# A change to a kernel

A Trainium2 kernel in Tile for eight cores. Each change is traced through the code before it is run; then its result is given, and at the end why.

## The inputs

From the reference program:

~~~python
D_MODEL = 1024
BATCH = 1
SEQ = 1024
DEPTH = 1
D_MIX = D_MODEL
ATTN_HEADS = 8
ATTN_HEAD_DIM = 64
ATTN_WIDTH = ATTN_HEADS * ATTN_HEAD_DIM
MLSTM_HEADS = 4
MLSTM_HEAD_DIM = 128
MLSTM_WIDTH = MLSTM_HEADS * MLSTM_HEAD_DIM
DILATED_PATTERNS = ((128, 1), (512, 4), (2048, 16))
ATTN_BLOCK = 128
ROPE_THETA = 500000.0
ROPE_DIM = ATTN_HEAD_DIM // 4
CONV_WIDTH = 4
MLSTM_CHUNK = 64
D_FF = 4 * D_MODEL
PLE_DIM = 256
RMS_EPS = 1e-6
IN_PROJ_WIDTH = 3 * ATTN_WIDTH + 4 * MLSTM_WIDTH + 2 * MLSTM_HEADS
kernel_name = "hymba_dilated_attn_mlstm_block"
_first_inputs = setup_float32
~~~

The reference program's inputs, by name, type and shape, before any split over the cores:

~~~text
x: bfloat16 [1, 1024, 1024]
p: bfloat16 [1, 1, 1024, 256]
norm_mix_g: bfloat16 [1, 1024]
w_in: bfloat16 [1, 1024, 3592]
conv_w: bfloat16 [1, 4, 1024]
conv_b: bfloat16 [1, 1024]
gate_b: bfloat16 [1, 8]
mlstm_norm_g: bfloat16 [1, 512]
w_out: bfloat16 [1, 1024, 1024]
norm_mlp_g: bfloat16 [1, 1024]
w_up: bfloat16 [1, 1024, 4096]
w_down: bfloat16 [1, 4096, 1024]
norm_ple_g: bfloat16 [1, 1024]
w_ple_gate: bfloat16 [1, 1024, 1024]
w_ple: bfloat16 [1, 256, 1024]
final_norm_g: bfloat16 [1024]
~~~

## The kernel

This version passes the check below. Parts that the changes do not touch are left out, as marked.

~~~python
import math
from contextlib import ExitStack
import numpy as np
import ml_dtypes
from concourse import bass, mybir
from concourse.kernels.custom_comms.operand import get_peer_info
from concourse.libnrt import PhysicalAddress, logical_to_physical_core_id
F32 = mybir.dt.float32
BF = mybir.dt.bfloat16
AF = mybir.ActivationFunctionType
OP = mybir.AluOpType
GROUPS = [list(range(8))]
ALL = ("core_a", "core_b", "hbm")
EPS = 1e-6
BIG = 30000.0
def input_shard_spec():
    return {
        "x": (None, ALL, None),
        "p": (None, None, ALL, None),
        "mlstm_norm_g": (None, ALL),
        "w_up": (None, None, "hbm"),
        "w_down": (None, "hbm", None),
    }
def _tables():
# ... lines 25 to 31 left out
    C = np.ones((128, 1024))
    S = np.zeros((128, 1024))
# ... lines 34 to 69 left out
def kernel(tc, ins, outs):
# ... lines 71 to 73 left out
    pid = nc.partition_id()
    def bc(ap, n):
        return ap.unsqueeze(len(ap.shape)).to_broadcast(list(ap.shape) + [n])
    def after(a, b):
        tc.add_manual_dep(a.ins, b.ins.name, mybir.DependencyInfo(mybir.DependencyClass.Sync, mybir.DependencyReason.DATA),
                          reason="queue depth")
    with (
        tc.sbuf_pool(name="p0", bufs=1, side="left") as p0,
        tc.sbuf_pool(name="wu", bufs=1, side="right") as wu,
        tc.psum_pool(name="pb", bufs=2) as pbig,
        tc.psum_pool(name="pm", bufs=4) as pmed,
        ExitStack() as stack,
    ):
        cur = []
        def T(shape, dt, name, tag=None):
            pool = p0 if name in P0 else cur[0]
            return pool.tile(shape, dt, name=name, tag=tag or name)
        pa_cm = tc.sbuf_pool(name="pa", bufs=1, side="left")
        cur.append(pa_cm.__enter__())
        wk_cm = tc.sbuf_pool(name="wk", bufs=2, side="left")
        wk = wk_cm.__enter__()
        bulk = []
        def load(dst, src, first=None):
            d = nc.sync.dma_start(out=dst, in_=src)
            if first is not None:
                after(d, first)
            if len(bulk) >= 3:
                after(d, bulk[-3])
            bulk.append(d)
        def pair_send(cc, sem, dst, src):
            for arm in tc.SwitchCoreId([mybir.EngineType.Pool], n=128):
                peer = PhysicalAddress.from_phys(logical_to_physical_core_id(arm.logical ^ 1))
                mask = get_peer_info(arm.pa, peer).peer_dma_mask
                cc.remote_dma(dst, src, remote_sem=sem, pid=peer.pnc, routing_id=peer.rid, dma_engine_mask=mask)
                cc.wait_inc(sem, bin(mask).count("1"), acquire=[dst])
        x_sb = T([128, 1024], BF, "x_sb")
        nc.sync.dma_start(out=x_sb[:], in_=ins["x"][0])
        gv = T([8, 128], BF, "gv")
        nc.sync.dma_start(out=gv[:], in_=ins["norm_mix_g"][0].rearrange("(k p) -> k p", p=128))
        tab = {}
        def table(n):
            h = tabs[n]
            tab[n] = T(list(h.shape), h.dtype, "t_" + n)
            return nc.sync.dma_start(out=tab[n][:], in_=h[:, :])
        table("early")
        w_in = ins["w_in"][0].rearrange("(k p) n -> p k n", p=128)
        wg = T([128, 8, 8], BF, "wg")
        nc.sync.dma_start(out=wg[:], in_=w_in[:, :, 3584:3592])
        wq = T([128, 8, 128], BF, "wq")
        wa = T([128, 8, 128], BF, "wa")
        wn = T([128, 8, 192], BF, "wn")
        o0 = 1536
        c64 = pid * 64
        c2 = pid // 2
        for dst, o in ((wq, o0), (wa, 0)):
            for a in range(2):
                nc.gpsimd.dma_start(out=dst[:, :, 64 * a : 64 * a + 64], in_=w_in[:, :, bass.ds(c64 + o + 512 * a, 64)])
        cw = T([4, 128], BF, "cw")
        cbr = T([1, 128], BF, "cbr")
        for a in range(2):
            nc.sync.dma_start(out=cw[:, 64 * a : 64 * a + 64], in_=ins["conv_w"][0][:, bass.ds(c64 + 512 * a, 64)])
            nc.sync.dma_start(out=cbr[:, 64 * a : 64 * a + 64], in_=ins["conv_b"][:, bass.ds(c64 + 512 * a, 64)])
        gb = T([128, 2], BF, "gb")
        nc.sync.dma_start(out=gb[:, 0:1], in_=ins["gate_b"][0, bass.ds(c2, 1)].partition_broadcast(128))
        nc.sync.dma_start(out=gb[:, 1:2], in_=ins["gate_b"][0, bass.ds(c2 + 4, 1)].partition_broadcast(128))
        ident = tab["early"][:, 0:128]
        ones = T([128, 128], F32, "ones")
        nc.vector.memset(ones[:], 1.0)
# ... lines 142 to 145 left out
        def rstd(dst, ss, n, k, name, m=1.0):
            ms = p0.tile([128, 4], F32, name=name)
            nc.vector.tensor_scalar(out=ms[:, 0:k], in0=ss, scalar1=m / n, scalar2=m * EPS, op0=OP.mult, op1=OP.add)
            nc.gpsimd.tensor_tensor(out=dst, in0=ms[:, 0:k], in1=mhalf[:, 0:k], op=OP.pow)
        man = {mybir.EngineType.PE, mybir.EngineType.Activation, mybir.EngineType.DVE}
        manual = tc.manual_schedule(engines=man)
        manual.__enter__()
        wz = T([128, 128], BF, "wz")
        nc.vector.memset(wz[:], 0.0)
        wps = pbig.tile([128, 1024], F32, name="b")
        def warm(n):
            for _ in range(n):
                nc.tensor.matmul(wps[:, 0:128], wz[:], wz[:], start=True, stop=True)
        warm(20)
        sqj = T([128, 1024], BF, "sqj")
        ss0 = T([128, 1], F32, "ss0")
        nc.scalar.activation(out=sqj[:], in_=x_sb[:], func=AF.Square, accum_out=ss0[:])
        gps = pmed.tile([128, 24], BF, name="m")
        nc.tensor.transpose(gps[:, 0:8], gv[:], ident[0:8, 0:8])
        gT = T([128, 8], F32, "gT")
        nc.vector.tensor_copy(out=gT[:], in_=gps[:, 0:8])
        ups = pmed.tile([128, 8, 128], BF, name="m")
        for k in range(8):
            nc.tensor.transpose(ups[:, k, :], x_sb[:, 128 * k : 128 * k + 128], ident)
        uo = T([128, 2, 4, 128], BF, "uo")
        nc.vector.tensor_tensor(out=uo[:, 0], in0=ups[:, 0:4, :], in1=bc(gT[:, 0:4], 128), op=OP.mult)
        for k in range(4):
            nc.scalar.mul(uo[:, 1, k, :], ups[:, 4 + k, :], gT[:, 4 + k : 5 + k])
# ... lines 174 to 177 left out
        wgf = T([128, 8, 8], F32, "wgf")
        nc.vector.tensor_tensor(out=wgf[:], in0=wg[:], in1=bc(gT[:], 8), op=OP.mult)
        wgh = T([128, 8, 2, 8], BF, "wgh")
        nc.vector.tensor_copy(out=wgh[:, :, 0, :], in_=wgf[:])
        nc.vector.tensor_tensor(out=wgh[:, :, 1, :], in0=wgf[:], in1=wgh[:, :, 0, :], op=OP.subtract)
        gap = pmed.tile([128, 16], F32, name="m")
        for k in range(8):
            nc.tensor.matmul(gap[:, 0:16], xT[:, k, :], wgh[:, k], start=(k == 0), stop=(k == 7))
        g16 = T([128, 16], F32, "g16")
        nc.vector.tensor_scalar_mul(g16[:], gap[:, 0:16], val[:, 0:1])
        nc.vector.tensor_tensor(out=val[:, 1:9], in0=g16[:, 0:8], in1=g16[:, 8:16], op=OP.add)
        hl = T([128, 2, 9], BF, "hl")
        nc.vector.tensor_copy(out=hl[:, 0, :], in_=val[:])
        nc.vector.tensor_tensor(out=hl[:, 1, :], in0=val[:], in1=hl[:, 0, :], op=OP.subtract)
        gx = T([128, 8, 3, 2], BF, "gx")
        nc.vector.tensor_copy(out=gx[:, :, 0, :], in_=hl[:, :, 0].unsqueeze(1).to_broadcast([128, 8, 2]))
        gx5 = gx[:].rearrange("p (h a) t l -> p h a t l", a=2)
        for a in range(2):
            for l in range(2):
                nc.vector.tensor_copy(out=gx5[:, :, a, 1:3, l], in_=hl[:, l, 1:9].rearrange("p (t h) -> p h t", t=2))
        warm(36)
        cps = pmed.tile([128, 8], BF, name="m")
        nc.tensor.transpose(cps[:, 0:4], cw[:], ident[0:4, 0:4])
        cwT = T([128, 4], F32, "cwT")
# ... lines 202 to 208 left out
        grx = T([128, 8, 6], BF, "grx")
        with tc.collective(replica_groups=GROUPS, alternate_barrier_sems=True, shared_outs=[uT[:], grx[:]], sems=3) as cc:
            incs, trig = [], []
            for h in range(2):
                incs.append(cc.remote_dma_broadcast_einops(uT[:, h], uo[:, h], remote_sem=cc.sems[h], repeat="R p k t -> S p R k t"))
            incs.append(cc.remote_dma_broadcast_einops(grx[:], gx[:].rearrange("p s t l -> p s (t l)"), remote_sem=cc.sems[2],
                                                       rearrange="R p S f -> S p R f"))
            got = []
            for h in range(2):
                got.append(cc.wait_inc(cc.sems[h], incs[h], acquire=[uT[:, h]]))
            got.append(cc.wait_inc(cc.sems[2], incs[2], acquire=[grx[:]]))
        after(table("f32s"), got[0])
        after(table("sel"), got[0])
# ... lines 222 to 231 left out
        w_out = wu.tile([128, 8, 1024], BF, name="w_out", tag="wog")
        for q in range(4):
            load(w_out[:, 2 * q : 2 * q + 2, :], ins["w_out"][0].rearrange("(k p) n -> p k n", p=128)[:, 2 * q : 2 * q + 2, :])
        gb3 = {}
        for n, src in (("g2b", "norm_mlp_g"), ("g3b", "norm_ple_g"), ("fg", None)):
            gb3[n] = T([128, 1024], BF, n)
            load(gb3[n][:], (ins[src][0] if src else ins["final_norm_g"][:]).partition_broadcast(128))
        w_up = []
        for q in range(4):
            w_up.append(wu.tile([128, 8, 512], BF, name=f"w_up{q}"))
            for h in range(2):
                load(w_up[q][:, 4 * h : 4 * h + 4, :],
                     ins["w_up"][0].rearrange("(k p) n -> p k n", p=128)[:, 4 * h : 4 * h + 4, 512 * q : 512 * q + 512])
        identf, tri = tab["f32s"][:, 0:128], tab["f32s"][:, 128:256]
        tps = [pbig.tile([128, 1024], F32, name="b") for _ in range(2)]
        def projT(w, ps, g):
            for h in range(2):
                for k in range(4):
                    nc.tensor.matmul(ps[:, 512 * h : 512 * h + 512], w[:, 4 * g + k, :], uT[:, g, 4 * h : 4 * h + 4, k, :],
                                     start=(g == 0 and k == 0), stop=(g == 1 and k == 3))
        projT(wq, tps[0], 0)
        projT(wa, tps[1], 0)
        v3 = T([128, 8, 3], F32, "v3")
        grx4 = grx[:].rearrange("p c (t l) -> p c t l", l=2)
        nc.vector.tensor_tensor(out=v3[:], in0=grx4[:, :, :, 0], in1=grx4[:, :, :, 1], op=OP.add)
        rt = v3[:, :, 0]
        rbc = T([128, 1024], F32, "rbc")
        for h in range(2):
            ps = pmed.tile([128, 512], F32, name="m")
            for i in range(4):
                c = 4 * h + i
                for l in range(2):
                    nc.tensor.matmul(ps[:, 128 * i : 128 * i + 128], grx[:, c, l : l + 1].to_broadcast([128, 128]), ident,
                                     start=(l == 0), stop=(l == 1))
            nc.scalar.copy(rbc[:, 512 * h : 512 * h + 512], ps[:])
        fi = T([128, 2, 8], F32, "fi")
        for a in (1, 0):
            nc.vector.tensor_scalar_add(fi[:, a, :], v3[:, :, 1 + a], gbf[:, a : a + 1])
        rh = T([128, 8], F32, "rh")
        nc.vector.tensor_scalar_mul(rh[:], rt, 0.5)
        ab = T([128, 8], F32, "ab")
        nc.scalar.activation(out=ab[:], in_=fi[:, 1, :], func=AF.Abs)
        nc.scalar.activation(out=ab[:], in_=ab[:], func=AF.Exp, scale=-1.0)
        nc.scalar.activation(out=ab[:], in_=ab[:], func=AF.Ln, bias=1.0)
        projT(wq, tps[0], 1)
        projT(wa, tps[1], 1)
        xq = T([128, 1028], BF, "xq")
        nc.vector.memset(xq[:, 0:4], 0.0)
        qkr = T([128, 1024], BF, "qkr")
        for h in range(2):
            sl = slice(512 * h, 512 * h + 512)
            nc.vector.tensor_tensor(out=xq[:, 4 + 512 * h : 516 + 512 * h], in0=tps[0][:, sl], in1=rbc[:, sl], op=OP.mult)
        lf = T([128, 8], F32, "lf")
        nc.vector.scalar_tensor_tensor(out=lf[:], in0=fi[:, 1, :], scalar=0.0, in1=ab[:], op0=OP.min, op1=OP.subtract)
        zero8 = T([128, 8], F32, "zero8")
        nc.gpsimd.memset(zero8[:], 0.0)
        th = T([128, 1024], F32, "th")
        qkT = T([128, 2, 1024], BF, "qkT")
        def conv(h):
            zc = pmed.tile([128, 512], F32, name="m")
            nc.tensor.matmul(zc[:], cbr[:], onesb[:], start=True, stop=False)
            for j in range(4):
                nc.tensor.matmul(zc[:], dg[:, j, :], xq[:, 512 * h + j + 1 : 512 * h + j + 513], start=False, stop=(j == 3))
            nc.scalar.activation(out=th[:, 512 * h : 512 * h + 512], in_=zc[:], func=AF.Tanh, scale=0.5)
            return zc
        def silu(h, zc):
            hs = slice(512 * h, 512 * h + 512)
            for a in range(2):
                sl = slice(64 * a, 64 * a + 64)
                nc.vector.scalar_tensor_tensor(out=qkT[0:64, a, hs], in0=th[sl, hs], scalar=1.0, in1=zc[sl, :],
                                               op0=OP.add, op1=OP.mult)
        V = T([128, 8, 129], BF, "V")
        nc.gpsimd.memset(V[:, :, 128:129], 1.0)
        og = T([128, 8, 64], F32, "og")
        def nat(b, dve):
            ps = pmed.tile([128, 2, 256], F32, name="m")
            for i in range(2):
                c = 2 * b + i
                for k in range(8):
                    nc.tensor.matmul(ps[:, i, 0:192], uT[:, k // 4, c, k % 4, :], wn[:, k, :], start=(k == 0), stop=(k == 7))
            for i in range(2):
                c = 2 * b + i
                nc.scalar.activation(out=og[:, c, :], in_=ps[:, i, 128:192], func=AF.Tanh, scale=rh[:, c : c + 1])
                if not dve:
                    nc.scalar.mul(V[:, c, 0:128], ps[:, i, 0:128], v3[:, c, 0:1])
            if dve:
                nc.vector.tensor_tensor(out=V[:, 2 * b : 2 * b + 2, 0:128], in0=ps[:, :, 0:128],
                                        in1=bc(v3[:, 2 * b : 2 * b + 2, 0], 128), op=OP.mult)
        zc0 = conv(0)
        zc1 = conv(1)
        bps = pmed.tile([128, 2, 8], F32, name="m")
        nc.tensor.matmul(bps[:, 0, :], tri, lf[:], start=True, stop=True)
        nc.tensor.matmul(bps[:, 1, :], ones[:], lf[:], start=True, stop=True)
        for h in range(2):
            sl = slice(512 * h, 512 * h + 512)
            nc.vector.tensor_tensor(out=qkr[:, sl], in0=tps[1][:, sl], in1=rbc[:, sl], op=OP.mult)
        silu(0, zc0)
        Bc = T([128, 2, 8], F32, "Bc")
        nc.vector.tensor_copy(out=Bc[:], in_=bps[:])
        inc8 = T([128, 8], F32, "inc8")
        nc.vector.tensor_tensor_scan(out=inc8[:], data0=Bc[:, 1, :], data1=zero8[:], initial=0.0, op0=OP.add, op1=OP.add)
        B = T([128, 8], F32, "B")
        nc.vector.tensor_tensor(out=B[:], in0=inc8[:], in1=Bc[:, 1, :], op=OP.subtract)
        nc.vector.tensor_tensor(out=B[:], in0=B[:], in1=Bc[:, 0, :], op=OP.add)
        a_ = T([128, 8], F32, "a_")
        nc.vector.tensor_tensor(out=a_[:], in0=fi[:, 0, :], in1=B[:], op=OP.subtract)
        silu(1, zc1)
        with tc.collective(replica_groups=GROUPS, alternate_barrier_sems=True, shared_outs=[qkT[64:128]], sems=1) as cc:
            pair_send(cc, cc.sems[0], qkT[64:128], qkT[0:64])
        rps = pbig.tile([128, 1024], F32, name="b")
        for h in range(2):
            nc.tensor.matmul(rps[:, 512 * h : 512 * h + 512], tab["early"][:, 128:256], qkr[:, 512 * h : 512 * h + 512], start=True, stop=True)
        aps = pmed.tile([128, 128], F32, name="m")
        nc.tensor.transpose(aps[0:8, :], a_[:], identf)
        aT = T([8, 128], F32, "aT")
        nc.vector.tensor_copy(out=aT[:], in_=aps[0:8, :])
        cm = T([8, 128], F32, "cm")
        nc.vector.tensor_tensor_scan(out=cm[:], data0=aT[:], data1=aT[:], initial=-3.0e38, op0=OP.max, op1=OP.max)
        d8 = T([8, 8], F32, "d8")
        nc.vector.tensor_scalar_mul(d8[:], identf[0:8, 0:8], cm[:, 127:128])
        nat(0, False)
        mps = pmed.tile([128, 2, 8], F32, name="m")
        nc.tensor.transpose(mps[:, 0, :], cm[:], identf[0:8, 0:8])
        nc.tensor.matmul(mps[:, 1, :], ones[0:8, :], d8[:], start=True, stop=True)
        rs = T([128, 1024], BF, "rs")
        qk = T([64, 2, 1024], BF, "qk")
        nc.gpsimd.tensor_tensor(out=qkr[:], in0=qkr[:], in1=tab["rope"][:, 128:1152], op=OP.mult)
        for h in range(2):
            hs = slice(512 * h, 512 * h + 512)
            nc.vector.tensor_tensor(out=rs[:, hs], in0=rps[:, hs], in1=tab["rope"][:, 1152 + 512 * h : 1664 + 512 * h], op=OP.mult)
        mm = T([128, 2, 8], F32, "mm")
        nc.vector.tensor_copy(out=mm[:], in_=mps[:])
        A9 = T([128, 9], F32, "A9")
        nc.gpsimd.memset(A9[:, 0:1], 0.0)
        nc.vector.tensor_tensor_scan(out=A9[:, 1:9], data0=mm[:, 1, :], data1=mm[:, 1, :], initial=0.0, op0=OP.max, op1=OP.max)
        apv = T([8, 8], F32, "apv")
        ap1 = T([8, 1], F32, "ap1")
        nc.vector.tensor_tensor(out=apv[:], in0=A9[0:8, 0:8], in1=identf[0:8, 0:8], op=OP.mult)
        nc.vector.reduce_sum(out=ap1[:], in_=apv[:], axis=mybir.AxisListType.X)
        Mr = T([8, 128], F32, "Mr")
        nc.vector.tensor_scalar_max(Mr[:], cm[:], ap1[:])
        Mh = T([8, 2, 128], BF, "Mh")
        nc.vector.tensor_copy(out=Mh[:, 0, :], in_=Mr[:])
        nc.vector.tensor_tensor(out=Mh[:, 1, :], in0=Mr[:], in1=Mh[:, 0, :], op=OP.subtract)
        for h in range(2):
            hs = slice(512 * h, 512 * h + 512)
            for a in range(2):
                sl = slice(64 * a, 64 * a + 64)
                nc.vector.tensor_tensor(out=qk[:, a, hs], in0=qkr[sl, hs], in1=rs[sl, hs], op=OP.add)
        M = T([128, 8], F32, "M")
        nc.vector.tensor_tensor(out=M[:], in0=mm[:, 0, :], in1=A9[:, 0:8], op=OP.max)
        ex = T([128, 4, 8], F32, "ex")
        nc.vector.tensor_tensor(out=ex[:, 0, :], in0=A9[:, 0:8], in1=M[:], op=OP.subtract)
        nc.vector.tensor_tensor(out=ex[:, 1, :], in0=a_[:], in1=A9[:, 1:9], op=OP.subtract)
        nc.vector.tensor_tensor(out=ex[:, 2, :], in0=A9[:, 0:8], in1=A9[:, 1:9], op=OP.subtract)
        lnf = math.log(4.0 * math.sqrt(128.0))
        nc.vector.scalar_tensor_tensor(out=ex[:, 3, :], in0=M[:], scalar=-1.0, in1=B[:], op0=OP.mult, op1=OP.subtract)
        nc.vector.tensor_scalar_add(ex[:, 3, :], ex[:, 3, :], lnf)
        nat(1, False)
        nc.scalar.activation(out=ex[:], in_=ex[:], func=AF.Exp)
        dec = T([128, 65, 7], F32, "dec")
        nc.gpsimd.memset(ex[:, 2, 0:1], 0.0)
        nc.gpsimd.tensor_copy(out=dec[:], in_=ex[:, 2, 0:7].unsqueeze(1).to_broadcast([128, 65, 7]))
        W = T([128, 8, 128], BF, "W")
        sel = tab["sel"][:].rearrange("c (a p) -> c a p", p=128)
        def wmask(b):
            ps = pmed.tile([128, 4, 128], F32, name="m")
            nc.tensor.matmul(ps[:], ident, tab["rope"][:, 0:128].unsqueeze(1).to_broadcast([128, 4, 128]), start=True, stop=False,
                             skip_group_check=True)
            for i in range(4):
                for l in range(2):
                    nc.tensor.matmul(ps[:, i, :], sel[:, 4 * b + i, :], Mh[:, l, :], start=False, stop=(l == 1), skip_group_check=True)
            for i in range(4):
                c = 4 * b + i
                nc.scalar.activation(out=W[:, c, :], in_=ps[:, i, :], func=AF.Exp, scale=-1.0, bias=a_[:, c : c + 1])
        snd_a = T([128, 8, 64], BF, "snd_a")
        snd_m = T([128, 8, 66], BF, "snd_m")
        st = {}
        def scores(c):
            n = 128 * (c + 1)
            ps = pbig.tile([128, 1024], F32, name="b")
            for a in range(0, n, 512):
                e = min(n, a + 512)
                nc.tensor.matmul(ps[:, a:e], qk[:, 0, 128 * c : 128 * c + 128], qk[:, 1, a:e], start=True, stop=True)
            sm = wk.tile([128, 1024], F32, name="sm")
            nm = wk.tile([128, 1], F32, name="nm")
            nc.vector.tensor_tensor_reduce(out=sm[:, 0:n], in0=ps[:, 0:n], in1=tab["lmask"][:, 1024 - n :], scale=-1.0,
                                           scalar=3.0e38, op0=OP.add, op1=OP.min, accum_out=nm[:])
            P = wk.tile([128, 1024], BF, name="P")
            den = wk.tile([128, 1], F32, name="den")
            nc.scalar.activation(out=P[:, 0:n], in_=sm[:, 0:n], func=AF.Exp, scale=-1.0, bias=nm[:], accum_out=den[:])
            st[c] = [P, den, None]
        def flip(c):
            pt = pmed.tile([128, 8, 128], BF, name="m")
            for a in range(c + 1):
                nc.tensor.transpose(pt[:, a, :], st[c][0][:, 128 * a : 128 * a + 128], ident)
            PT = wk.tile([128, 8, 128], BF, name="PT")
            nc.scalar.copy(PT[:, 0 : c + 1, :], pt[:, 0 : c + 1, :])
            st[c][2] = PT
        def mix(c):
            P, den, PT = st[c]
            rd = wk.tile([128, 1], F32, name="rd")
            nc.vector.reciprocal(out=rd[:], in_=den[:])
            ov = pmed.tile([128, 64], F32, name="m")
            for a in range(c + 1):
                nc.tensor.matmul(ov[:, 0:64], PT[:, a, :], V[:, a, 0:64], start=(a == 0), stop=(a == c))
            nc.vector.tensor_scalar_mul(snd_a[:, c, :], ov[:, 0:64], rd[:])
        qT, kT = qkT[:, 0, :], qkT[:, 1, :]
        kn = T([128, 8, 128], BF, "kn")
        vs = T([128, 8, 65], BF, "vs")
        PS = T([128, 8, 128], BF, "PS")
        Cb = T([128, 65, 7], BF, "Cb")
        num = T([128, 8, 65], F32, "num")
        D = T([128, 8], F32, "D")
# ... lines 446 to 448 left out
        def m_kn():
            kps = pmed.tile([128, 8, 128], BF, name="m")
            for c in range(8):
                nc.tensor.transpose(kps[:, c, :], kT[:, 128 * c : 128 * c + 128], ident)
            nc.scalar.copy(kn[:], kps[:])
        def m_ps(b):
            ps = pmed.tile([128, 4, 128], F32, name="m")
            for i in range(4):
                c = 4 * b + i
                nc.tensor.matmul(ps[:, i, :], kT[:, 128 * c : 128 * c + 128], qT[:, 128 * c : 128 * c + 128], start=True, stop=True)
            nc.vector.tensor_tensor(out=PS[:, 4 * b : 4 * b + 4, :], in0=ps[:], in1=W[:, 4 * b : 4 * b + 4, :], op=OP.mult)
        def m_state():
            ps = pmed.tile([128, 65, 7], F32, name="m")
            for c in range(7):
                nc.tensor.matmul(ps[:, :, c], kn[:, c, :], vs[:, c, :], start=True, stop=True)
            nc.vector.tensor_tensor_scan(out=Cb[:].rearrange("p e c -> p (e c)"), data0=dec[:].rearrange("p e c -> p (e c)"),
                                         data1=ps[:].rearrange("p e c -> p (e c)"), initial=0.0, op0=OP.mult, op1=OP.add)
        def m_pj(b):
            pj = pmed.tile([128, 4, 128], F32, name="m")
            for i in range(4):
                c = 4 * b + i
                nc.tensor.matmul(pj[:, i, 0:65], PS[:, c, :], V[:, c, 64:129], start=True, stop=True)
            nc.scalar.copy(num[:, 4 * b : 4 * b + 4, :], pj[:, :, 0:65])
        def m_out(b):
            pi = pmed.tile([128, 4, 128], F32, name="m")
            lo = 1 if b == 0 else 0
            for i in range(lo, 4):
                c = 4 * b + i
                nc.tensor.matmul(pi[:, i, 0:65], qT[:, 128 * c : 128 * c + 128], Cb[:, :, c - 1], start=True, stop=True)
            cs = slice(4 * b + lo, 4 * b + 4)
            nc.vector.tensor_tensor(out=h2q65[:, lo:4, :], in0=pi[:, lo:4, 0:65], in1=bc(ex[:, 0, cs], 65), op=OP.mult)
            nc.vector.tensor_tensor(out=num[:, cs, :], in0=num[:, cs, :], in1=h2q65[:, lo:4, :], op=OP.add)
            cs = slice(4 * b, 4 * b + 4)
            nc.vector.tensor_tensor(out=D[:, cs], in0=num[:, cs, 64], in1=ex[:, 3, cs], op=OP.max)
            nc.vector.scalar_tensor_tensor(out=D[:, cs], in0=num[:, cs, 64], scalar=-1.0, in1=D[:, cs], op0=OP.mult, op1=OP.max)
            nc.vector.reciprocal(out=D[:, cs], in_=D[:, cs])
            nc.vector.tensor_tensor(out=hh[:, cs, :], in0=num[:, cs, 0:64], in1=bc(D[:, cs], 64), op=OP.mult)
            nc.scalar.activation(out=h2q[:, cs, :], in_=hh[:, cs, :], func=AF.Square)
            nc.vector.tensor_tensor(out=snd_m[:, cs, 0:64], in0=hh[:, cs, :], in1=og[:, cs, :], op=OP.mult)
        def m_ss(b):
            cs = slice(4 * b, 4 * b + 4)
            nc.vector.reduce_sum(out=ssm[:, cs], in_=h2q[:, cs, :], axis=mybir.AxisListType.X)
            nc.vector.tensor_copy(out=snd_m[:, cs, 64], in_=ssm[:, cs])
            nc.vector.tensor_tensor(out=snd_m[:, cs, 65], in0=ssm[:, cs], in1=snd_m[:, cs, 64], op=OP.subtract)
        h2q65 = T([128, 4, 65], F32, "h2q65")
        scores(7)
        wmask(0)
        scores(6)
        nat(2, True)
        wmask(1)
        nat(3, True)
        nc.gpsimd.tensor_scalar(out=og[:], in0=og[:], scalar1=1.0, scalar2=0.5, op0=OP.add, op1=OP.mult)
        nc.gpsimd.tensor_tensor(out=og[:], in0=og[:], in1=mg[:].unsqueeze(1).to_broadcast([128, 8, 64]), op=OP.mult)
        flip(7)
        m_kn()
        nc.vector.tensor_tensor(out=vs[:], in0=V[:, :, 64:129], in1=bc(ex[:, 1, :], 65), op=OP.mult)
        flip(6)
        scores(5)
        mix(7)
        m_ps(0)
        mix(6)
        m_ps(1)
        flip(5)
        scores(4)
        m_state()
        m_pj(0)
        mix(5)
        flip(4)
        scores(3)
        m_pj(1)
        m_out(0)
        mix(4)
        flip(3)
        scores(2)
        m_out(1)
        mix(3)
        flip(2)
        scores(1)
        m_ss(0)
        m_ss(1)
        mix(2)
        flip(1)
        scores(0)
        mix(1)
        flip(0)
        mix(0)
        reca = T([128, 8, 64], BF, "reca")
        recm = T([128, 8, 66], BF, "recm")
        with tc.collective(replica_groups=GROUPS, alternate_barrier_sems=True, shared_outs=[reca[:], recm[:]], sems=2) as cc:
            for sem, dst, src in ((cc.sems[0], reca, snd_a), (cc.sems[1], recm, snd_m)):
                inc = cc.remote_dma_broadcast_einops(dst[:], src[:], remote_sem=sem, rearrange="R p S f -> S p R f")
                cc.wait_inc(sem, inc, acquire=[dst[:]])
        pps = pmed.tile([128, 2, 128], BF, name="m")
        for k in range(2):
# ... lines 543 to 546 left out
        for h in range(2):
            plp = pmed.tile([128, 512], F32, name="m")
# ... lines 549 to 553 left out
        pa_cm.__exit__(None, None, None)
        pb = stack.enter_context(tc.sbuf_pool(name="pbb", bufs=1, side="left", reuse_waits="tile"))
        cur[0] = pb
        w_dn = []
        for q in range(4):
            w_dn.append(pb.tile([128, 4, 1024], BF, name=f"w_dn{q}"))
# ... lines 560 to 572 left out
        for g, src in ((0, reca), (1, rm)):
            ps = pmed.tile([128, 4, 128], BF, name="m")
# ... lines 575 to 577 left out
        hp = [pbig.tile([128, 1024], F32, name="b") for _ in range(2)]
        hb = T([128, 1024], BF, "hb")
        h1 = T([128, 1024], F32, "h1")
        u2 = pb.tile([128, 2, 8, 128], BF, name="u2")
# ... lines 582 to 586 left out
        w_gt = wu.tile([128, 8, 1024], BF, name="w_gt", tag="wog")
# ... lines 588 to 590 left out
        for h in range(2):
# ... lines 592 to 594 left out
            ps = pmed.tile([128, 4, 128], BF, name="m")
# ... lines 596 to 598 left out
        with tc.collective(replica_groups=GROUPS, alternate_barrier_sems=True, shared_outs=[u2[:, 1]], sems=1) as cc:
# ... lines 600 to 604 left out
        nc.vector.reciprocal(out=r2[:], in_=r2[:])
        aT = pb.tile([128, 2, 16, 128], BF, name="aTm")
        for s in range(2):
            for b in range(4):
                ps = pmed.tile([128, 4, 128], F32, name="m")
# ... lines 610 to 612 left out
                rl = pb.tile([128, 4, 128], F32, name="rl", bufs=2)
                nc.scalar.activation(out=rl[:], in_=ps[:], func=AF.Relu)
                nc.vector.tensor_tensor(out=aT[:, s, 4 * b : 4 * b + 4, :], in0=rl[:], in1=rl[:], op=OP.mult)
        def down(s, yp, sl):
            for f in range(16):
                nc.tensor.matmul(yp[:, 0:512], aT[:, s, f, :], w_dn[f // 4][:, f % 4, sl], start=(f == 0), stop=(f == 15))
        ysn = pb.tile([128, 1024], F32, name="ysn")
        yrc = pb.tile([128, 1024], F32, name="yrc")
        for h in range(2):
            y1 = pbig.tile([128, 1024], F32, name="b")
# ... lines 623 to 625 left out
        with tc.collective(replica_groups=GROUPS, alternate_barrier_sems=True, shared_outs=[yrc[:]], sems=1) as cc:
            pair_send(cc, cc.sems[0], yrc[:], ysn[:])
        nc.vector.scalar_tensor_tensor(out=h1[:], in0=yrc[:], scalar=r2[:], in1=h1[:], op0=OP.mult, op1=OP.add)
        hb2 = pb.tile([128, 1024], BF, name="hb2")
        h2 = pb.tile([128, 1024], F32, name="h2")
        ss2 = T([128, 2], F32, "ss2")
        u3 = pb.tile([128, 8, 128], BF, name="u3")
        for h in range(2):
            sl = slice(512 * h, 512 * h + 512)
            yp = pbig.tile([128, 1024], F32, name="b")
# ... lines 636 to 639 left out
            ps = pmed.tile([128, 4, 128], BF, name="m")
# ... lines 641 to 647 left out
        gp = [pmed.tile([128, 512], F32, name="m") for _ in range(2)]
        tg = pb.tile([128, 1024], F32, name="tg")
# ... lines 650 to 665 left out
        ob = pb.tile([128, 2, 512], BF, name="ob")
# ... lines 667 to 669 left out
        oa = pb.tile([128, 2, 8, 512], BF, name="oa")
        with tc.collective(replica_groups=GROUPS, alternate_barrier_sems=True, shared_outs=[oa[:]], sems=2) as cc:
            incs = [cc.remote_dma_broadcast_einops(oa[:, h], ob[:, h], remote_sem=cc.sems[h], repeat="R p f -> S p R f") for h in range(2)]
            for h in range(2):
                cc.wait_inc(cc.sems[h], incs[h], acquire=[oa[:, h]])
        for h in range(2):
            nc.sync.dma_start(out=out[0].rearrange("(r p) f -> p r f", p=128)[:, :, 512 * h : 512 * h + 512], in_=oa[:, h])
~~~

## The check

Each version is built for the chip and then run in the instruction-level simulator with its race detector on. The run must end, and the outputs must be finite and agree with the reference within bounds. A version can fail by a data race, a semaphore race, a deadlock, NaN or inf, wrong values, a read of memory that it has not written, or a refusal by the build. The simulator fills memory that was never written with NaN and refuses most reads of bytes that still belong to an earlier tile. Tile gives a tile its slot at its first write; tiles of one tag take their slots in the order in which the code first writes them, while other ready work may be reordered; a deadlock over slots is found when the kernel is built. The race detector takes semaphore waits and drains, with what follows from them, as order. Queue order serves between TensorE's matmuls and transposes, except in the row-tile case below; on another engine it does not order a compute instruction's write after an earlier compute instruction's read, whatever the distance. It also counts as data races, when nothing orders them, two engines on one PSUM bank and 32-partition quadrant, reads included; two matmuls from different row tiles of one tiling mode into one bank and quadrant; and two Pool instructions in which different Q7 cores both read or both write the same 16 partitions, the cores being counted from each operand's start partition. A wait on an engine's compute instruction covers its earlier compute instructions. Most reads of SBUF or PSUM bytes last written under another tensor's name are refused, padding included.

## Change 1, to the kernel above

~~~diff
--- before.py
+++ after.py
@@ -90,7 +90,7 @@
             return pool.tile(shape, dt, name=name, tag=tag or name)
         pa_cm = tc.sbuf_pool(name="pa", bufs=1, side="left")
         cur.append(pa_cm.__enter__())
-        wk_cm = tc.sbuf_pool(name="wk", bufs=2, side="left")
+        wk_cm = tc.sbuf_pool(name="wk", bufs=3, side="left")
         wk = wk_cm.__enter__()
         bulk = []
         def load(dst, src, first=None):
@@ -108,26 +108,27 @@
                 cc.wait_inc(sem, bin(mask).count("1"), acquire=[dst])
         x_sb = T([128, 1024], BF, "x_sb")
         nc.sync.dma_start(out=x_sb[:], in_=ins["x"][0])
-        gv = T([8, 128], BF, "gv")
-        nc.sync.dma_start(out=gv[:], in_=ins["norm_mix_g"][0].rearrange("(k p) -> k p", p=128))
         tab = {}
         def table(n):
             h = tabs[n]
             tab[n] = T(list(h.shape), h.dtype, "t_" + n)
             return nc.sync.dma_start(out=tab[n][:], in_=h[:, :])
         table("early")
+        gv = T([8, 128], BF, "gv")
+        nc.sync.dma_start(out=gv[:], in_=ins["norm_mix_g"][0].rearrange("(k p) -> k p", p=128))
         w_in = ins["w_in"][0].rearrange("(k p) n -> p k n", p=128)
-        wg = T([128, 8, 8], BF, "wg")
-        nc.sync.dma_start(out=wg[:], in_=w_in[:, :, 3584:3592])
         wq = T([128, 8, 128], BF, "wq")
         wa = T([128, 8, 128], BF, "wa")
         wn = T([128, 8, 192], BF, "wn")
         o0 = 1536
         c64 = pid * 64
         c2 = pid // 2
-        for dst, o in ((wq, o0), (wa, 0)):
+        for dst, o in ((wa, 0), (wq, o0)):
             for a in range(2):
-                nc.gpsimd.dma_start(out=dst[:, :, 64 * a : 64 * a + 64], in_=w_in[:, :, bass.ds(c64 + o + 512 * a, 64)])
+                nc.sync.dma_start(out=dst[:, :, 64 * a : 64 * a + 64], in_=w_in[:, :, bass.ds(c64 + o + 512 * a, 64)])
+            if dst is wa:
+                wg = T([128, 8, 8], BF, "wg")
+                nc.sync.dma_start(out=wg[:], in_=w_in[:, :, 3584:3592])
         cw = T([4, 128], BF, "cw")
         cbr = T([1, 128], BF, "cbr")
         for a in range(2):
@@ -150,13 +151,13 @@
         man = {mybir.EngineType.PE, mybir.EngineType.Activation, mybir.EngineType.DVE}
         manual = tc.manual_schedule(engines=man)
         manual.__enter__()
-        wz = T([128, 128], BF, "wz")
+        wz = T([128, 512], BF, "wz")
         nc.vector.memset(wz[:], 0.0)
         wps = pbig.tile([128, 1024], F32, name="b")
         def warm(n):
             for _ in range(n):
-                nc.tensor.matmul(wps[:, 0:128], wz[:], wz[:], start=True, stop=True)
-        warm(20)
+                nc.tensor.matmul(wps[:, 0:512], wz[:, 0:128], wz[:], start=True, stop=True)
+        warm(3)
         sqj = T([128, 1024], BF, "sqj")
         ss0 = T([128, 1], F32, "ss0")
         nc.scalar.activation(out=sqj[:], in_=x_sb[:], func=AF.Square, accum_out=ss0[:])
@@ -180,6 +181,7 @@
         wgh = T([128, 8, 2, 8], BF, "wgh")
         nc.vector.tensor_copy(out=wgh[:, :, 0, :], in_=wgf[:])
         nc.vector.tensor_tensor(out=wgh[:, :, 1, :], in0=wgf[:], in1=wgh[:, :, 0, :], op=OP.subtract)
+        warm(5)
         gap = pmed.tile([128, 16], F32, name="m")
         for k in range(8):
             nc.tensor.matmul(gap[:, 0:16], xT[:, k, :], wgh[:, k], start=(k == 0), stop=(k == 7))
@@ -195,7 +197,7 @@
         for a in range(2):
             for l in range(2):
                 nc.vector.tensor_copy(out=gx5[:, :, a, 1:3, l], in_=hl[:, l, 1:9].rearrange("p (t h) -> p h t", t=2))
-        warm(36)
+        warm(2)
         cps = pmed.tile([128, 8], BF, name="m")
         nc.tensor.transpose(cps[:, 0:4], cw[:], ident[0:4, 0:4])
         cwT = T([128, 4], F32, "cwT")
@@ -244,13 +246,13 @@
                      ins["w_up"][0].rearrange("(k p) n -> p k n", p=128)[:, 4 * h : 4 * h + 4, 512 * q : 512 * q + 512])
         identf, tri = tab["f32s"][:, 0:128], tab["f32s"][:, 128:256]
         tps = [pbig.tile([128, 1024], F32, name="b") for _ in range(2)]
-        def projT(w, ps, g):
-            for h in range(2):
+        def projT(w, ps, g, hs=(0, 1)):
+            for h in hs:
                 for k in range(4):
                     nc.tensor.matmul(ps[:, 512 * h : 512 * h + 512], w[:, 4 * g + k, :], uT[:, g, 4 * h : 4 * h + 4, k, :],
                                      start=(g == 0 and k == 0), stop=(g == 1 and k == 3))
+        projT(wa, tps[1], 0)
         projT(wq, tps[0], 0)
-        projT(wa, tps[1], 0)
         v3 = T([128, 8, 3], F32, "v3")
         grx4 = grx[:].rearrange("p c (t l) -> p c t l", l=2)
         nc.vector.tensor_tensor(out=v3[:], in0=grx4[:, :, :, 0], in1=grx4[:, :, :, 1], op=OP.add)
@@ -273,16 +275,10 @@
         nc.scalar.activation(out=ab[:], in_=fi[:, 1, :], func=AF.Abs)
         nc.scalar.activation(out=ab[:], in_=ab[:], func=AF.Exp, scale=-1.0)
         nc.scalar.activation(out=ab[:], in_=ab[:], func=AF.Ln, bias=1.0)
-        projT(wq, tps[0], 1)
         projT(wa, tps[1], 1)
         xq = T([128, 1028], BF, "xq")
-        nc.vector.memset(xq[:, 0:4], 0.0)
+        nc.gpsimd.memset(xq[:, 0:4], 0.0)
         qkr = T([128, 1024], BF, "qkr")
-        for h in range(2):
-            sl = slice(512 * h, 512 * h + 512)
-            nc.vector.tensor_tensor(out=xq[:, 4 + 512 * h : 516 + 512 * h], in0=tps[0][:, sl], in1=rbc[:, sl], op=OP.mult)
-        lf = T([128, 8], F32, "lf")
-        nc.vector.scalar_tensor_tensor(out=lf[:], in0=fi[:, 1, :], scalar=0.0, in1=ab[:], op0=OP.min, op1=OP.subtract)
         zero8 = T([128, 8], F32, "zero8")
         nc.gpsimd.memset(zero8[:], 0.0)
         th = T([128, 1024], F32, "th")
@@ -317,15 +313,12 @@
             if dve:
                 nc.vector.tensor_tensor(out=V[:, 2 * b : 2 * b + 2, 0:128], in0=ps[:, :, 0:128],
                                         in1=bc(v3[:, 2 * b : 2 * b + 2, 0], 128), op=OP.mult)
-        zc0 = conv(0)
-        zc1 = conv(1)
+        lf = T([128, 8], F32, "lf")
+        nc.vector.scalar_tensor_tensor(out=lf[:], in0=fi[:, 1, :], scalar=0.0, in1=ab[:], op0=OP.min, op1=OP.subtract)
         bps = pmed.tile([128, 2, 8], F32, name="m")
         nc.tensor.matmul(bps[:, 0, :], tri, lf[:], start=True, stop=True)
         nc.tensor.matmul(bps[:, 1, :], ones[:], lf[:], start=True, stop=True)
-        for h in range(2):
-            sl = slice(512 * h, 512 * h + 512)
-            nc.vector.tensor_tensor(out=qkr[:, sl], in0=tps[1][:, sl], in1=rbc[:, sl], op=OP.mult)
-        silu(0, zc0)
+        projT(wq, tps[0], 1, (0,))
         Bc = T([128, 2, 8], F32, "Bc")
         nc.vector.tensor_copy(out=Bc[:], in_=bps[:])
         inc8 = T([128, 8], F32, "inc8")
@@ -335,30 +328,36 @@
         nc.vector.tensor_tensor(out=B[:], in0=B[:], in1=Bc[:, 0, :], op=OP.add)
         a_ = T([128, 8], F32, "a_")
         nc.vector.tensor_tensor(out=a_[:], in0=fi[:, 0, :], in1=B[:], op=OP.subtract)
-        silu(1, zc1)
-        with tc.collective(replica_groups=GROUPS, alternate_barrier_sems=True, shared_outs=[qkT[64:128]], sems=1) as cc:
-            pair_send(cc, cc.sems[0], qkT[64:128], qkT[0:64])
-        rps = pbig.tile([128, 1024], F32, name="b")
-        for h in range(2):
-            nc.tensor.matmul(rps[:, 512 * h : 512 * h + 512], tab["early"][:, 128:256], qkr[:, 512 * h : 512 * h + 512], start=True, stop=True)
         aps = pmed.tile([128, 128], F32, name="m")
         nc.tensor.transpose(aps[0:8, :], a_[:], identf)
+        projT(wq, tps[0], 1, (1,))
+        for h in range(2):
+            sl = slice(512 * h, 512 * h + 512)
+            nc.vector.tensor_tensor(out=qkr[:, sl], in0=tps[1][:, sl], in1=rbc[:, sl], op=OP.mult)
         aT = T([8, 128], F32, "aT")
         nc.vector.tensor_copy(out=aT[:], in_=aps[0:8, :])
         cm = T([8, 128], F32, "cm")
         nc.vector.tensor_tensor_scan(out=cm[:], data0=aT[:], data1=aT[:], initial=-3.0e38, op0=OP.max, op1=OP.max)
         d8 = T([8, 8], F32, "d8")
         nc.vector.tensor_scalar_mul(d8[:], identf[0:8, 0:8], cm[:, 127:128])
-        nat(0, False)
+        rps = pbig.tile([128, 1024], F32, name="b")
+        for h in range(2):
+            nc.tensor.matmul(rps[:, 512 * h : 512 * h + 512], tab["early"][:, 128:256], qkr[:, 512 * h : 512 * h + 512], start=True, stop=True)
         mps = pmed.tile([128, 2, 8], F32, name="m")
         nc.tensor.transpose(mps[:, 0, :], cm[:], identf[0:8, 0:8])
         nc.tensor.matmul(mps[:, 1, :], ones[0:8, :], d8[:], start=True, stop=True)
+        for h in range(2):
+            sl = slice(512 * h, 512 * h + 512)
+            nc.vector.tensor_tensor(out=xq[:, 4 + 512 * h : 516 + 512 * h], in0=tps[0][:, sl], in1=rbc[:, sl], op=OP.mult)
+        nat(0, True)
+        zc0 = conv(0)
+        zc1 = conv(1)
         rs = T([128, 1024], BF, "rs")
         qk = T([64, 2, 1024], BF, "qk")
-        nc.gpsimd.tensor_tensor(out=qkr[:], in0=qkr[:], in1=tab["rope"][:, 128:1152], op=OP.mult)
         for h in range(2):
             hs = slice(512 * h, 512 * h + 512)
             nc.vector.tensor_tensor(out=rs[:, hs], in0=rps[:, hs], in1=tab["rope"][:, 1152 + 512 * h : 1664 + 512 * h], op=OP.mult)
+        nc.vector.tensor_tensor(out=qkr[:], in0=qkr[:], in1=tab["rope"][:, 128:1152], op=OP.mult)
         mm = T([128, 2, 8], F32, "mm")
         nc.vector.tensor_copy(out=mm[:], in_=mps[:])
         A9 = T([128, 9], F32, "A9")
@@ -373,25 +372,10 @@
         Mh = T([8, 2, 128], BF, "Mh")
         nc.vector.tensor_copy(out=Mh[:, 0, :], in_=Mr[:])
         nc.vector.tensor_tensor(out=Mh[:, 1, :], in0=Mr[:], in1=Mh[:, 0, :], op=OP.subtract)
-        for h in range(2):
-            hs = slice(512 * h, 512 * h + 512)
-            for a in range(2):
-                sl = slice(64 * a, 64 * a + 64)
-                nc.vector.tensor_tensor(out=qk[:, a, hs], in0=qkr[sl, hs], in1=rs[sl, hs], op=OP.add)
-        M = T([128, 8], F32, "M")
-        nc.vector.tensor_tensor(out=M[:], in0=mm[:, 0, :], in1=A9[:, 0:8], op=OP.max)
-        ex = T([128, 4, 8], F32, "ex")
-        nc.vector.tensor_tensor(out=ex[:, 0, :], in0=A9[:, 0:8], in1=M[:], op=OP.subtract)
-        nc.vector.tensor_tensor(out=ex[:, 1, :], in0=a_[:], in1=A9[:, 1:9], op=OP.subtract)
-        nc.vector.tensor_tensor(out=ex[:, 2, :], in0=A9[:, 0:8], in1=A9[:, 1:9], op=OP.subtract)
-        lnf = math.log(4.0 * math.sqrt(128.0))
-        nc.vector.scalar_tensor_tensor(out=ex[:, 3, :], in0=M[:], scalar=-1.0, in1=B[:], op0=OP.mult, op1=OP.subtract)
-        nc.vector.tensor_scalar_add(ex[:, 3, :], ex[:, 3, :], lnf)
-        nat(1, False)
-        nc.scalar.activation(out=ex[:], in_=ex[:], func=AF.Exp)
-        dec = T([128, 65, 7], F32, "dec")
-        nc.gpsimd.memset(ex[:, 2, 0:1], 0.0)
-        nc.gpsimd.tensor_copy(out=dec[:], in_=ex[:, 2, 0:7].unsqueeze(1).to_broadcast([128, 65, 7]))
+        for a in range(2):
+            sl = slice(64 * a, 64 * a + 64)
+            nc.vector.tensor_tensor(out=qk[:, a, :], in0=qkr[sl, :], in1=rs[sl, :], op=OP.add)
+        nat(1, True)
         W = T([128, 8, 128], BF, "W")
         sel = tab["sel"][:].rearrange("c (a p) -> c a p", p=128)
         def wmask(b):
@@ -417,25 +401,32 @@
             nm = wk.tile([128, 1], F32, name="nm")
             nc.vector.tensor_tensor_reduce(out=sm[:, 0:n], in0=ps[:, 0:n], in1=tab["lmask"][:, 1024 - n :], scale=-1.0,
                                            scalar=3.0e38, op0=OP.add, op1=OP.min, accum_out=nm[:])
+            st[c] = [sm, nm, None, None]
+        def expo(c):
+            n = 128 * (c + 1)
+            sm, nm = st[c][:2]
             P = wk.tile([128, 1024], BF, name="P")
             den = wk.tile([128, 1], F32, name="den")
             nc.scalar.activation(out=P[:, 0:n], in_=sm[:, 0:n], func=AF.Exp, scale=-1.0, bias=nm[:], accum_out=den[:])
-            st[c] = [P, den, None]
+            st[c] = [P, den, None, None]
         def flip(c):
             pt = pmed.tile([128, 8, 128], BF, name="m")
             for a in range(c + 1):
                 nc.tensor.transpose(pt[:, a, :], st[c][0][:, 128 * a : 128 * a + 128], ident)
+            st[c][2] = pt
+        def unload(c):
             PT = wk.tile([128, 8, 128], BF, name="PT")
-            nc.scalar.copy(PT[:, 0 : c + 1, :], pt[:, 0 : c + 1, :])
-            st[c][2] = PT
-        def mix(c):
-            P, den, PT = st[c]
-            rd = wk.tile([128, 1], F32, name="rd")
-            nc.vector.reciprocal(out=rd[:], in_=den[:])
+            nc.scalar.copy(PT[:, 0 : c + 1, :], st[c][2][:, 0 : c + 1, :])
+            st[c][3] = PT
+        def pv(c):
             ov = pmed.tile([128, 64], F32, name="m")
             for a in range(c + 1):
-                nc.tensor.matmul(ov[:, 0:64], PT[:, a, :], V[:, a, 0:64], start=(a == 0), stop=(a == c))
-            nc.vector.tensor_scalar_mul(snd_a[:, c, :], ov[:, 0:64], rd[:])
+                nc.tensor.matmul(ov[:, 0:64], st[c][3][:, a, :], V[:, a, 0:64], start=(a == 0), stop=(a == c))
+            st[c][2] = ov
+        def fin(c):
+            rd = wk.tile([128, 1], F32, name="rd")
+            nc.vector.reciprocal(out=rd[:], in_=st[c][1][:])
+            nc.vector.tensor_scalar_mul(snd_a[:, c, :], st[c][2][:, 0:64], rd[:])
         qT, kT = qkT[:, 0, :], qkT[:, 1, :]
         kn = T([128, 8, 128], BF, "kn")
         vs = T([128, 8, 65], BF, "vs")
@@ -492,46 +483,88 @@
             nc.vector.tensor_tensor(out=snd_m[:, cs, 65], in0=ssm[:, cs], in1=snd_m[:, cs, 64], op=OP.subtract)
         h2q65 = T([128, 4, 65], F32, "h2q65")
         scores(7)
+        silu(0, zc0)
+        silu(1, zc1)
+        with tc.collective(replica_groups=GROUPS, alternate_barrier_sems=True, shared_outs=[qkT[64:128]], sems=1) as cc:
+            pair_send(cc, cc.sems[0], qkT[64:128], qkT[0:64])
+        expo(7)
+        scores(6)
+        M = T([128, 8], F32, "M")
+        nc.vector.tensor_tensor(out=M[:], in0=mm[:, 0, :], in1=A9[:, 0:8], op=OP.max)
+        ex = T([128, 4, 8], F32, "ex")
+        nc.vector.tensor_tensor(out=ex[:, 0, :], in0=A9[:, 0:8], in1=M[:], op=OP.subtract)
+        nc.vector.tensor_tensor(out=ex[:, 1, :], in0=a_[:], in1=A9[:, 1:9], op=OP.subtract)
+        nc.vector.tensor_tensor(out=ex[:, 2, :], in0=A9[:, 0:8], in1=A9[:, 1:9], op=OP.subtract)
+        lnf = math.log(4.0 * math.sqrt(128.0))
+        nc.vector.scalar_tensor_tensor(out=ex[:, 3, :], in0=M[:], scalar=-1.0, in1=B[:], op0=OP.mult, op1=OP.subtract)
+        nc.vector.tensor_scalar_add(ex[:, 3, :], ex[:, 3, :], lnf)
+        nat(2, True)
+        flip(7)
+        expo(6)
+        nc.scalar.activation(out=ex[:], in_=ex[:], func=AF.Exp)
+        dec = T([128, 65, 7], F32, "dec")
+        nc.gpsimd.memset(ex[:, 2, 0:1], 0.0)
+        nc.gpsimd.tensor_copy(out=dec[:], in_=ex[:, 2, 0:7].unsqueeze(1).to_broadcast([128, 65, 7]))
+        unload(7)
+        scores(5)
         wmask(0)
-        scores(6)
-        nat(2, True)
-        wmask(1)
         nat(3, True)
         nc.gpsimd.tensor_scalar(out=og[:], in0=og[:], scalar1=1.0, scalar2=0.5, op0=OP.add, op1=OP.mult)
         nc.gpsimd.tensor_tensor(out=og[:], in0=og[:], in1=mg[:].unsqueeze(1).to_broadcast([128, 8, 64]), op=OP.mult)
-        flip(7)
+        flip(6)
+        expo(5)
+        nc.vector.tensor_tensor(out=vs[:], in0=V[:, :, 64:129], in1=bc(ex[:, 1, :], 65), op=OP.mult)
+        unload(6)
+        scores(4)
+        pv(7)
+        fin(7)
         m_kn()
-        nc.vector.tensor_tensor(out=vs[:], in0=V[:, :, 64:129], in1=bc(ex[:, 1, :], 65), op=OP.mult)
-        flip(6)
-        scores(5)
-        mix(7)
+        flip(5)
+        expo(4)
+        unload(5)
+        scores(3)
+        wmask(1)
         m_ps(0)
-        mix(6)
+        pv(6)
+        fin(6)
+        flip(4)
+        expo(3)
+        unload(4)
         m_ps(1)
-        flip(5)
-        scores(4)
         m_state()
+        scores(2)
+        pv(5)
+        fin(5)
+        flip(3)
         m_pj(0)
-        mix(5)
-        flip(4)
-        scores(3)
+        expo(2)
+        unload(3)
+        scores(1)
         m_pj(1)
         m_out(0)
-        mix(4)
-        flip(3)
-        scores(2)
+        pv(4)
+        fin(4)
+        flip(2)
+        expo(1)
+        unload(2)
+        scores(0)
         m_out(1)
-        mix(3)
-        flip(2)
-        scores(1)
+        pv(3)
+        fin(3)
+        flip(1)
+        expo(0)
+        unload(1)
         m_ss(0)
+        pv(2)
+        fin(2)
+        flip(0)
         m_ss(1)
-        mix(2)
-        flip(1)
-        scores(0)
-        mix(1)
-        flip(0)
-        mix(0)
+        unload(0)
+        pv(1)
+        fin(1)
+        pv(0)
+        fin(0)
+        warm(4)
         reca = T([128, 8, 64], BF, "reca")
         recm = T([128, 8, 66], BF, "recm")
         with tc.collective(replica_groups=GROUPS, alternate_barrier_sems=True, shared_outs=[reca[:], recm[:]], sems=2) as cc:
~~~

### Trace

1. The hunks, in order.
- `wk` goes from `bufs=2` to `bufs=3`: tags `sm`, `nm`, `P`, `den`, `PT`, `rd`.
- The `gv` load moves behind `table("early")`. `wa` and `wq` now load on `nc.sync`, `wa` first, and `wg` loads between them.
- `wz` becomes [128, 512]. `warm` writes `wps[:, 0:512]`. The counts become 3, 5 (new) and 2.
- `projT` takes `hs`, and group 0 now runs `wa`/`tps[1]` before `wq`/`tps[0]`.
- `projT(wq, tps[0], 1)` splits into h=0 and h=1. The `xq` and `lf` code moves later, and the `xq` memset goes to Pool.
- `conv`, `silu`, the pair exchange and `qkr` move. `nat(0)` and `nat(1)` take the DVE branch. The first rope product goes from Pool to DVE.
- The `qk` add is merged over the two halves. `M`, `ex` and `dec` move behind `scores(6)`.
- `scores` splits off `expo`, `flip` splits off `unload`, and `mix` becomes `pv` and `fin`.
- The main sequence is rewritten and ends with `warm(4)`, which touches `wps` again (tag `b`, `bufs=2`).

2. Space for `wk`. One more slot costs `sm` 4096 + `P` 2048 + `PT` 2048 bytes, plus three small padded tiles, so a little over 8 KiB per partition. `wz` adds 768 bytes. The total cannot be formed, since `P0` and several tiles are in left-out lines. A rough sum of the printed tiles lies well under the usable 208 KiB the Trainium skill gives, so no refusal can be shown from this.

3. Loads. Is a dynamic slice legal on `nc.sync`? `cw` already uses `bass.ds(c64 + 512 * a, 64)` on that queue. There is no cast, since `w_in` loads into BF tiles without one elsewhere on `nc.sync`, and casting is what the Trainium skill's DMA page reserves for the GpSimd queue. `wg` is still loaded before `wgf` reads it, and `gv` before its transpose. These are tracked dependencies.

4. Warm shape. lhsT is `wz[:, 0:128]`, rhs is 512 columns, and the output is 512 fp32 = 2048 bytes, one bank. `memset(wz[:], 0.0)` covers all 512 columns. The operands are legal.

5. The slots of tag `b`. Who holds the two slots when `tps` is first written?
- `wps = pbig.tile(...)` is first written by `warm(3)`: slot 0.
- The next first write is `projT(wa, tps[1], 0)`: slot 1.
- The next is `projT(wq, tps[0], 0)`. A third tile of the tag needs a slot, so either `wps` or `tps[1]` must be released first.

`tps[1]` cannot be released there. `projT(wa, tps[1], 1)` writes it later on the PE, and `qkr` reads it later on DVE.

`wps` is released after its last accessor. Before the change that was `warm(36)`, ahead of both `tps` tiles, so slot 0 came free in time. Now the accessors are `warm(3)`, `warm(5)`, `warm(2)` and, after `fin(0)`, `warm(4)`. The closure `warm` names `wps[:, 0:512]`, and no printed line gives `wps` a new tile in between.

6. Can the PE run `warm(4)` early? `man` contains `mybir.EngineType.PE` and `manual.__enter__()` precedes all of this, so the PE keeps written order. `warm(4)` stands behind `pv(0)`, which needs `PT` from `unload(0)`, `P` from `expo(0)` and `ps` from `scores(0)`. `scores(0)` in turn needs `qk`, hence `rps`, which is also a `b` tile.

So `projT(wq, tps[0], 0)` waits for the release of `wps`. That release waits for `warm(4)`, and `warm(4)` waits behind `projT(wq, tps[0], 0)` on the same engine. The cycle closes whatever the timing. With the PE order unfixed it would still close only if slots moved, and a tile keeps its slot until its release. Left-out lines could in principle rebind `wps`, but nothing printed does so, and the earlier version had no use for it.

7. The rest of tag `b`, leaving `wps` aside. `rps` follows `tps[1]`, whose last reader, the `qkr` product, is written before it. `scores(7)` needs the slot of `tps[0]`, whose `xq` reads precede it. `scores(6)` needs the slot of `rps`, whose `rs` reads precede it. These are in order.

8. Tag `m`, `bufs=4`. `aps`, `mps`, `nat(0)` and `zc0` come in order. `zc1` takes the slot of `aps`, which was read by `aT`. `nat(1)` then takes the slot of `nat(0)` or of `mps`, both read before it in written order. `zc0` and `zc1` live until `silu`, behind `scores(7)`. `nat(2)` is written after `silu`. No cycle arises here.

9. Tag `sm`, three slots. `scores(7)`, `scores(6)` and `scores(5)` take them. `scores(4)` needs the slot of `sm` 7, read by `expo(7)` earlier. For `P`, `expo(4)` needs the slot of 7, whose `flip(7)` is already written. For `PT`, `unload(4)` needs the slot of 7, read by `pv(7)` earlier. Last trip: `unload(0)` takes the slot of 3, read by `pv(3)` before it. `den` 7 is read by `fin(7)` before `expo(4)` reuses it. All close.

10. New operands. In `nat(0, True)` the DVE op has one PSUM input and an SBUF broadcast, which is legal. The `xq` memset on Pool is in SBUF. The DVE rope product works in place at equal addresses. In the `qk` add, `qkr[sl, :]` and `rs[sl, :]` start on the same quadrant. `ex` is written in all four rows before its Exp. `dec` follows the Pool memset of `ex[:, 2, 0:1]`, with the same 16 partitions per core. The accumulation of `tps[0]` still starts at g=0, k=0 for each half, and each half has its own bank, so splitting h=0 from h=1 with `aps` between them clears no foreign bits.

11. Pair exchange. `qkT[0:64]` is filled by both `silu` calls before `pair_send`. `m_kn` and `m_ps` read the received half after `wait_inc(..., acquire=[dst])`. The order holds.

12. Weighing. Steps 2 to 4 and 7 to 11 leave no certain fault. Steps 5 and 6 give a slot cycle on every schedule: two slots of `b` must hold `wps`, `tps[1]` and `tps[0]` at once, because `warm(4)` prolongs `wps` to the end of attention. It should be met while the kernel is built, before any simulated run. The forecast is a deadlock over slots.

Verdict before the run: it deadlocks (chance of passing: 4 in 100).

### Result

The version deadlocked.

~~~text
concourse.bass_interp.DeadlockException: Deadlock detected!
Tile b_281 (needed by I-291, InstMatmult from kernel.py::252) is waiting for a slot of tag 'b' (without tag= or offset=, a tile's tag is its name) of pool 'pb' (bufs=2); all of that tag's slots are held by b_153, b_282.
If the tiles on a line above must be live at the same time, raise bufs= for their tag or give some of them another tag.
Core 0, ins I-292, InstMatmult from kernel.py::252 deadlocked waiting for instruction I-291, InstMatmult from kernel.py::252 to start in instruction I-292
Core 0, ins I-293, InstMatmult from kernel.py::252 deadlocked waiting for instruction I-292, InstMatmult from kernel.py::252 to start in instruction I-293
Core 0, ins I-298, InstMatmult from kernel.py::252 deadlocked waiting for instruction I-294, InstMatmult from kernels/tile_own_f
~~~

## Trying a fix

Steps 5 and 6 found this: the waiting b_281 is tps[0], first written by I-291 in projT; the holders are b_153, which is wps, and b_282, tps[1]. The closing warm(4) set it off. It needs its own late tile; the last printed message line is cut.

~~~diff
--- before.py
+++ after.py
@@ -565,4 +565,5 @@
         pv(0)
         fin(0)
+        wps = pbig.tile([128, 1024], F32, name="b")
         warm(4)
         reca = T([128, 8, 64], BF, "reca")
~~~

Rebinding wps ends the first tile at warm(2), so tps[0] gets its slot. The closure writes the new tile after scores(0), in the slot of scores(1), whose DVE read is earlier; hp follows. No bytes are added. Tags m, sm, P, den and PT close in written order. What remains is the unproven SBUF total with wk at three slots, and a race that the build fault may have hidden. Chance of passing: 85 in 100.

The patched version passed the check.

The run confirms that the slot cycle is gone and that no later fault stops this check. It was not run on a chip. The patch cures the fault: the closing `warm(4)` writes its own tile and all four of its matmuls stay, so no part of the change is given up. The other `warm` calls share the first tile before `tps` needs slots, so no other printed place needs mending. No hunk was tested alone.

## Why change 1 failed

The rule that decides the case is Tile's: a tile holds its slot until its last access, and a tag has `bufs` slots. A helper closure that names a tile counts as an access wherever it is called. Before the change the last printed call was `warm(36)`, written ahead of both `tps` tiles, and that protected these lines. The build stops while the instructions are being ordered, so no program exists and nothing reaches a chip.

The trace in hindsight. Steps 5 and 6 decided it, by the true cause, and the message confirms both holders and the waiting matmul.

One clause of step 6 is wrong: "With the PE order unfixed it would still close only if slots moved". The `warm(4)` matmuls read only `wz` and write `wps`, so without the fixed PE order they could run early and release the slot; the cycle rests on `manual_schedule`.

Recounts agree: 768 more bytes for `wz`, 8192 plus three small tiles for `wk`, and `unload(0)` reusing the slot of chunk 3.

The pass of the patched version settles the doubts closed in steps 2 to 4 and 7 to 11 as far as the check goes. Step 2's space sum could not count the tiles in left-out lines.

To carry over. When a change adds a later use of a tile captured by a helper closure, extend that tile's life to the new use and recount the slots of its tag against every tile first written in between, above all on an engine whose order is fixed by `manual_schedule`.
